# A change to a kernel

A Trainium2 kernel in raw Bass. Each change is traced through the code before it is run; then its result is given, and at the end why.

## The inputs

From the reference program:

~~~python
D_MODEL = 1024
BATCH = 1
SEQ = 512
DEPTH = 2
HEAD_DIM = 64
ATTN_HEADS = 8
ATTN_KV_HEADS = 2
ATTN_GROUP = ATTN_HEADS // ATTN_KV_HEADS
WINDOW = 128
ATTN_BLOCK = 128
ROPE_THETA = 10000.0
RET_HEADS = 4
RET_DK = 64
RET_DV = 64
RET_CHUNK = 128
GLA_HEADS = 4
GLA_DK = 32
GLA_DV = 64
GLA_CHUNK = 64
GLA_GATE_RANK = 16
GLA_GATE_NORMALIZER = 16.0
EPS = 1e-6
ATTN_W = ATTN_HEADS * HEAD_DIM
RET_W = RET_HEADS * RET_DV
GLA_W = GLA_HEADS * GLA_DV
D_MIX = ATTN_W + RET_W + GLA_W
IN_SIZES = (
    ATTN_HEADS * HEAD_DIM, ATTN_KV_HEADS * HEAD_DIM, ATTN_KV_HEADS * HEAD_DIM, ATTN_W,
    RET_HEADS * RET_DK, RET_HEADS * RET_DK, RET_HEADS * RET_DV, RET_W,
    GLA_HEADS * GLA_DK, GLA_HEADS * GLA_DK, GLA_HEADS * GLA_DV, GLA_W,
    GLA_GATE_RANK,
)
D_IN = sum(IN_SIZES)
IN_SPLITS = [int(s) for s in np.cumsum(IN_SIZES)[:-1]]
Q_BLOCK = 128
LN_EPS = 1e-5
RMS_EPS = 1e-5
N_BUCKETS = 32
MAX_DISTANCE = 2048
N_BIAS_COLS = 16
A_HEADS = 4
A_QK = 64
A_V = 128
D_V = 64
def setup_inputs(seed=0):
    out = dict(first_inputs(seed))
    for name, value in second_inputs(seed + 1).items():
        if name != "x":
            out[name + "_2"] = value
    return out
def setup_inputs(seed=0):
    import zlib
    import numpy as np
    out = dict(_drawn_inputs(seed))
    spreads = {}
    factors = {'pre_norm_gain': 3.238,
     'post_norm_gain': 5.763,
     'attn_sinks': 8.0,
     'gla_gate_b': 8.0,
     'gla_norm_gain': 7.901,
     'ev_lambda_2': 3.077,
     'ev_subln_2': 8.0,
     'od_cmp_pe_2': 7.821,
     'od_q_norm_2': 8.0,
     'od_kv_norm_2': 8.0,
     'ffn_conv_b_2': 8.0}
    for name, (base, spread) in spreads.items():
        noise = np.random.default_rng([zlib.crc32(name.encode()), seed]).standard_normal(out[name].shape)
        drawn = base * np.exp(spread * noise) if base else spread * noise
        out[name] = jnp.asarray(drawn.astype(out[name].dtype))
    for name, factor in factors.items():
        out[name] = (out[name] * factor).astype(out[name].dtype)
    return out
~~~

## The kernel

This version passes the check below. Parts that the changes do not touch are left out, as marked.

~~~python
from contextlib import ExitStack
import numpy as np
import concourse.bass as bass
from concourse import mybir
F32 = mybir.dt.float32
F32R = mybir.dt.float32r
I32 = mybir.dt.int32
ACT = mybir.ActivationFunctionType
ALU = mybir.AluOpType
AX = mybir.AxisListType
P = 128
T = 512
B = 128
NB = T // B
D = 1024
KD = D // P
NEG = -1e30
LAYERS = 2
# ... lines 19 to 23 left out
SLOTS = 4
TILE = T * 4
HSPAN = 896
BUCKETS = 32
WIDEST = 1280
NTILES = 34
# ... lines 30 to 38 left out
def constants():
# ... lines 40 to 43 left out
    for n, half in enumerate((32, 16)):
        for m in range(P):
            if m % (2 * half) < half:
                rot[n, m + half, m] = -1
            else:
                rot[n, m - half, m] = 1
    ones = np.ones((P, P))
# ... lines 51 to 57 stand in the diff
    out["mla_rope"] = np.stack([np.cos(ang), np.sin(ang)], 1)
    j, i = np.arange(P)[:, None], np.arange(T)[None]
    gam = 1 - 2.0 ** (-5 - np.arange(4))
    out["decay"] = np.stack([np.where(i >= j, g ** np.maximum(i - j, 0), 0) / 8 for g in gam], 1)
# ... lines 62 to 79 left out
        self.given, self.taken, self.last = {}, {}, None
        self.job = self.seg = self.turn = self.group = self.sq = self.step = 0
        self.emptied = {"act": 0, "dve": 0}
        self.first = self.depth = self.base = 0
    def signals(self, sem):
        self.given[id(sem)] = self.given.get(id(sem), 0) + 1
        self.last = (sem, self.given[id(sem)])
        return sem
    def after(self, sem, n=1):
        self.taken[id(sem)] = self.taken.get(id(sem), 0) + n
        return self.taken[id(sem)]
# ... lines 91 to 97 left out
def build(nc, io, cst, out, stop=None):
    ctx = ExitStack()
    with ctx:
        ends = {"end": -(-nc.sbuf_base // 32) * 32}
# ... lines 102 to 106 left out
        X = sb("X", [KD, T])
        H = sb("H", [KD, T])
        Z = sb("Z", [NTILES, T])
        BIAS = sb("BIAS", [8 * HSPAN])
        RING = sb("RING", [2 * SLOTS, 8, P])
        S = sb("S", [2, WIDEST])
        E = sb("E", [2, WIDEST])
        ends["end"] += 64
        ET = sb("ET", [2, WIDEST // B, B])
        HI = split("HI", 8, ends["E"] + 2 * TILE)
        LO = split("LO", 8, ends["H"])
# ... lines 118 to 123 left out
        MATS = sb("MATS", [8, P])
        SMALL = sb("SMALL", [1000])
# ... lines 126 to 138 left out
        VEC = sb("VEC", [366])
# ... lines 140 to 143 left out
        IDN, ROT64, ROT32, ONES_D, ONES_64, ONES_128, ONES_384, ONES_256 = (MATS[:, i, :] for i in range(8))
# ... lines 145 to 153 left out
        BMOD, LNG, LNB, CONVB = (VEC[:, c0:c0 + a * n].rearrange("p (a k) -> p a k", a=a)
# ... lines 155 to 165 left out
        WINDOW = BIAS[:, 2560:2816]
# ... lines 167 to 169 left out
        ROPE = BIAS[:, 3584:5632].rearrange("p (a t) -> p a t", a=4)
        GK1 = BIAS[:, 5632:6400]
        BFULL4 = BIAS[:, 0:2048].rearrange("p (h x) -> p h x", h=4)
        BD4 = BIAS[:, 3072:5120].rearrange("p (h x) -> p h x", h=4)
        BWIN = BIAS[:, 2048:3072].rearrange("p (h x) -> p h x", h=4)
# ... lines 175 to 181 stand in the diff
        VC = SMALL[0:31, 576:704].rearrange("p (g d) -> p g d", g=2)
        H1 = SMALL[:, 704:828].rearrange("p (h c) -> p h c", h=2)
        GATES = SMALL[:, 860:956]
        SQ4 = S.rearrange("p a t -> p (a t)")[:, 0:2048].rearrange("p (a t) -> p a t", a=4)
        RS4 = ET.rearrange("p a b q -> p (a b q)")[:, 0:2048].rearrange("p (a t) -> p a t", a=4)
        STAT = S.rearrange("p a t -> p (a t)").rearrange("p (a t) -> p a t", a=5)
        SQS, XSUM, SQSUM, MEAN2 = STAT[:, 0:2, :], STAT[:, 2, :], STAT[:, 3, :], STAT[:, 4, :]
        MEAN = STAT[:, 3, :]
# ... lines 190 to 195 stand in the diff
        PRODUCT = BIAS[:, 6144:6656]
        CMPIN = BIAS[:, 0:1984].rearrange("p (a l c) -> p a l c", a=2, l=16)
        def z(i, n=1):
            return Z[:, i, :] if n == 1 else Z[:, i:i + n, :].rearrange("p a t -> p (a t)")
        def ztok(i, tt, c0, n):
# ... lines 201 to 203 left out
        HOT_CUTS = [(c, min(T, VEC_LEN - c)) for c in range(0, VEC_LEN, T)]
        PAIR_S = S.rearrange("p a t -> p (a t)")[:, 0:1542].rearrange("p (r a t) -> p r a t", r=3, a=2)
        E_FLAT = E.rearrange("p a t -> p (a t)")
        PAIR_ET = ET.rearrange("p a b q -> p (a b q)")[:, 1024:2560].rearrange("p (r a b q) -> p r a b q", r=3, a=2, b=2)
        def pair_e(r, a, n):
            return E_FLAT[:, 257 * (2 * r + a):257 * (2 * r + a) + n]
        def spare(name, offset, shape):
            return nc.alloc_sbuf_tensor_at(name, [P] + shape, F32, offset=offset)
        WSPLIT = ends["RING"] + SLOTS * 2 * TILE
        GPROD = [spare("GPROD0", ends["E"] + 1544 * 4, [16, P])[:, :, :], spare("GPROD1", WSPLIT, [16, P])[:, :, :]]
        GK2 = [spare("GKEY0", ends["MROPE"], [8, P])[:, :, :], spare("GKEY1", WSPLIT + 4 * TILE, [8, P])[:, :, :]]
        RET_E = [spare("RETE0", WSPLIT + 4 * TILE, [2, T])[:, :, :], spare("RETE1", WSPLIT + 6 * TILE, [2, T])[:, :, :]]
        GQ_OWN = spare("GQ_OWN", WSPLIT + 6 * TILE, [2, T])
        GQ1, GQ2 = (z(29), GQ_OWN[:, 0, :]), (z(30), GQ_OWN[:, 1, :])
        UNIT_AT, UNIT_BLOCKS = (0, 2560, 3328, 5376, 6912), (3, 0, 2, 1)
        SE = [spare(f"SE{i}", ends["S"] + 4 * UNIT_AT[i], [UNIT_AT[i + 1] - UNIT_AT[i]]) for i in range(4)]
        ET_SLOTS = [spare(f"ETW{i}", WSPLIT + i * TILE, [4, P])[:, :, :] for i in range(8)] \
            + [MROPE[:, i, :].rearrange("p (a q) -> p a q", a=4) for i in range(2)]
        GS, GTMP = [z(31), z(32), z(25), BIAS[:, 6400:6912]], z(33)
        def sem(name):
            return ctx.enter_context(nc.semaphore(name))
        pe_step, act_step, dve_step = sem("pe_step"), sem("act_step"), sem("dve_step")
        pe_met, act_met, dve_met = sem("pe_met"), sem("act_met"), sem("dve_met")
        const_in, x_in, table_out, bias_in, stored = (sem(n) for n in ("const_in", "x_in", "table_out", "bias_in", "stored"))
        sum_ready, mean_ready, msq_ready, mean_sq, var_ready, row_ready, sq_taken, mean_kept = (
            sem(n) for n in ("sum_ready", "mean_ready", "msq_ready", "mean_sq", "var_ready", "row_ready", "sq_taken", "mean_kept"))
        mod_dve = sem("mod_dve")
        first_in, rows_in, c_ready = sem("first_in"), sem("rows_in"), sem("c_ready")
        loaded = [sem(f"loaded{i}") for i in range(SLOTS)]
        mod_loaded = [sem(f"mod_loaded{k}") for k in range(KD)]
        mod_used, mod_rows, mod_columns, hot_in, pos_in, mats_in, mod_rows_dve, mod_added = (
            sem(n) for n in ("mod_used", "mod_rows", "mod_columns", "hot_in", "pos_in", "mats_in", "mod_rows_dve", "mod_added"))
        w_hi, w_split, w_used, hi_ready, lo_ready = (sem(n) for n in ("w_hi", "w_split", "w_used", "hi_ready", "lo_ready"))
        acc_ready, acc_free_act, acc_free_dve = sem("acc_ready"), sem("acc_free_act"), sem("acc_free_dve")
# ... lines 238 to 243 stand in the diff
            sem(f"swa_{n}") for n in ("scores", "free", "max", "exp", "recip", "probs", "turned", "turn_free", "values", "mixed"))
        ret_scores, ret_masked, ret_values, ret_mixed = (sem(f"ret_{n}") for n in ("scores", "masked", "values", "mixed"))
        gla_far, gla_far_free, gla_own, gla_near, gla_weighed, gla_values, gla_mixed, gla_sums = (
            sem(f"gla_{n}") for n in ("far", "far_free", "own", "near", "weighed", "values", "mixed", "sums"))
        conv_ready, gelu_ready, cmp_ready = sem("conv_ready"), sem("gelu_ready"), sem("cmp_ready")
        side_dve, side_act = sem("side_dve"), sem("side_act")
        def cols(w, c0, n, k0=0, nk=KD):
            return (0, n, nk, w[k0 * P:(k0 + nk) * P, c0:c0 + n].rearrange("(k p) n -> p k n", p=P))
        def at(part, d0):
            return (d0,) + part[1:]
        def job(kind, chunks, src, dst, how="copy", by="act", m=P, **more):
            return dict(kind=kind, chunks=chunks, src=src, dst=dst, how=how, by=by, m=m, **more)
        def feat(w, c0, src, dst, m=P, nk=KD, **more):
            chunks = [[cols(w, c0, m, k0, min(8, nk - k0))] for k0 in range(0, nk, 8)]
            return job("F", chunks, src, dst, m=m, **more)
        def followed(jobs, follower):
            got = []
            for n, j in enumerate(jobs):
                got.append(j)
                if n:
                    got.append(follower(jobs[n - 1]))
            got.append(follower(jobs[-1]))
            for n, g in enumerate(got):
# ... lines 267 to 278 stand in the diff
            return HI[:, k, :], LO[:, k, :]
# ... lines 280 to 300 left out
        def between(jobs, others):
# ... lines 302 to 307 left out
            for n, g in enumerate(got):
                if g["kind"] == "C2":
                    g["back"] = n - max(k for k in range(n) if got[k]["kind"] == "C")
                if "of" in g:
                    g["back"] = n - max(k for k in range(n) if got[k] is g["of"])
            return got
        AQ, AK, RQ, RK, AG, RG, GG, GQ, GK, AV, RV, GV, GAT, BT, Q1, Q2, LA, TMP = (
            0, 4, 6, 8, 10, 14, 16, 18, 19, 20, 21, 23, 25, 26, 27, 28, 31, 32)
# ... lines 316 to 330 stand in the diff
            return jobs
        def out_jobs(w, nk, how):
            if how == "copy":
                return [feat(w, 128 * n, src, z(n), nk=nk, n=n) for n in range(KD)]
            return [feat(w, 128 * n, src, X[:, n, :], nk=nk, how="res", by="dve", n=n) for n in range(KD)]
# ... lines 336 to 363 left out
        def cmp_jobs():
            got = []
            for kv in range(2):
                w1 = io["od_cmp_w1_2"][0, kv]
                for h in range(2):
                    got.append(dict(kind="C", by="act", how="gelu", kv=kv, h=h,
                                    chunks=[[cols(w1, 128 * h, P, 0, 8)], [cols(w1, 128 * h, P, 8, 8)]]))
                part = cols(io["od_cmp_w2_2"][0, kv], 0, 64, 0, 2)
                got.append(dict(kind="C2", by="act", how="kct" if kv == 0 else "vc", kv=kv, back=1,
                                chunks=[[part, at(part, 64)] if kv == 0 else [part]]))
# ... lines 374 to 395 left out
        def half(tile, h, t0, n):
            return Z[64 * (h % 2):64 * (h % 2) + 64, tile, t0:t0 + n]
        def hout(tile, h, b):
            return H[64 * (h % 2):64 * (h % 2) + 64, tile, b * B:b * B + B]
        def unit(groups, turns, values, dst, scale, joint=False, diff=False, gates=None, late=False):
# ... lines 401 to 414 left out
        def group(q, k, n, bias, side=False):
# ... lines 416 to 422 left out
        def swa_pairs():
            got = []
            for t in range(4):
                for b in range(NB):
# ... lines 427 to 433 stand in the diff
        MIX_SLOTS = 18
        def block_range(n):
            return range(n // B)
        def even_units():
            got = []
            for h0 in (0, 2):
                for b in UNIT_BLOCKS:
                    n = (b + 1) * B
                    bias = back(BFULL4[:, h0:h0 + 2, :], b * B + 127, n)
# ... lines 443 to 447 left out
            for t in range(2):
                for b in UNIT_BLOCKS:
                    groups, turns, values, c = [], [], [], 0
                    for br, view in ((0, BWIN), (1, BD4), (2, BD16)):
                        k0 = max(0, b - 1) if br == 0 else 0
# ... lines 453 to 463 left out
        def odd_units():
            got = []
            for t in range(4):
                g = t // 2
                for b in UNIT_BLOCKS:
# ... lines 469 to 473 left out
                    bias = back(BFULL8[:, 2 * t:2 * t + 2, :], B * b + 511, n)
# ... lines 475 to 482 left out
                    gates = [GATES[:, b * 24 + br * 8 + 2 * t:b * 24 + br * 8 + 2 * t + 2] for br in range(3)]
                    got.append(unit(groups, [[(a, 0, 31) for a in range(2)]] + fours(turns), values,
                                    H[:, t, b * B:b * B + B], 64 ** -0.5, gates=gates, late=b == 0))
            for t in range(4):
                for b in UNIT_BLOCKS:
# ... lines 488 to 491 left out
                    bias = back(CAUSAL, b * B + 127, n).unsqueeze(1).broadcast_to([P, 2, n])
# ... lines 493 to 557 left out
        def split_chunks():
            c, landed, n_jobs, n_used, got = 0, [0] * SLOTS, 0, 0, []
            for s, l in stages:
                n_jobs += BANKS.get(s, 0)
                for j in jobs_of(s, l):
                    for i, parts in enumerate(j["chunks"]):
                        landed[c % SLOTS] += 16 * len(parts)
                        if j["kind"] == "F":
                            last = i == len(j["chunks"]) - 1
                            n_used += not last
# ... lines 568 to 574 stand in the diff
        C_IN = 16 * 3
        ROWS_IN = 16 * sum(len(g) for g in VECTORS[1:])
        block = ctx.enter_context(nc.Block())
        @block.gpsimd
        def _(pool):
            n_const = [0]
            def load(dst, src):
                n_const[0] += 1
                pool.dma_start(dst, src).then_inc(const_in, 16)
# ... lines 584 to 593 stand in the diff
                load(DECAY, cst["decay"])
                load(UPPER, cst["upper"])
                load(WINDOW, cst["window"])
                load(SUBM, cst["sub"])
                load(HEADS, cst["heads"])
# ... lines 599 to 601 left out
        def _(sp):
            freed = []
            n_jobs, n_split, n_mod = 0, 0, KD + 3
            w_mod = io["w_mod"][0]
            sp.dma_start(XIN[:, 0:2, :], io["x"][0, 0:2 * P, :].rearrange("(b p) n -> p b n", p=P)).then_inc(x_in, 16)
# ... lines 607 to 613 left out
            for s, l in stages:
                js = jobs_of(s, l)
                n_jobs += BANKS.get(s, 0)
                for n, j in enumerate(js):
                    for parts in j["chunks"]:
# ... lines 619 to 623 left out
                        if j["kind"] == "M":
# ... lines 625 to 627 left out
                            continue
                        for d0, m, nk, part in parts:
                            sp.dma_start(RING[:, c % SLOTS, 0:nk, d0:d0 + m], part).then_inc(loaded[c % SLOTS], 16)
                        if j["kind"] == "F":
                            n_split += 1
# ... lines 633 to 639 stand in the diff
                    sp.dma_start(out.rearrange("(b p) n -> p b n", p=P)[:, :, k * P:k * P + 2 * P],
                                 XIN[:, :, k * P:k * P + 2 * P]).then_inc(stored, 16)
                sp.wait_ge(stored, 16 * KD // 2)
        @block.tensor
        def _(pe):
            me = Side()
            mm = nc.tensor.matmul
# ... lines 647 to 650 left out
            def begin(by):
                if me.job >= me.depth:
                    pe.wait_ge(*freed[me.job - me.depth])
# ... lines 654 to 658 left out
            def slot(parts):
                c = at_chunk[0] % SLOTS
                landed[c] += 16 * len(parts)
                pe.wait_ge(loaded[c], landed[c])
                at_chunk[0] += 1
                return RING[:, c], parts[0][2]
# ... lines 665 to 694 left out
            def last_sums(mean, squares):
                if mean:
                    pe.wait_ge(*freed[-1])
                    mm(MEAN_PS, ONES_D, X[:, KD - 1, :], start=False, stop=True).then_inc(me.signals(mean_ready), 1)
                pe.wait_ge(sq_ready, squares + KD)
                mm(MSQ_PS, ONES_D, SQS[:, (KD - 1) % 2, :], start=False, stop=True).then_inc(me.signals(msq_ready), 1)
            def square_sum(k, ring, squares):
                pe.wait_ge(sq_ready, squares + k + 1)
                mm(MSQ_PS, ONES_D, ring[:, k % 2, :], start=(k == 0), stop=(k == KD - 1)) \
                    .then_inc(me.signals(sq_taken if k < KD - 1 else msq_ready), 1)
            def linear(jobs, n_inputs, tail=None, meet=None, lag=LAG, at_step=None, also=None):
                n_taken, jobs = 0, list(jobs)
                if n_inputs > 1 and all(j["kind"] == "F" and j["chunks"][0][0][2] == n_inputs for j in jobs[0:2]):
# ... lines 708 to 713 stand in the diff
                        pe.wait_ge(*freed[me.job - 1 - j["back"]])
                    if j["kind"] == "R":
                        ins = mm(bank, j["rot"], j["of"]["dst"], start=True, stop=True)
                    elif j["kind"] == "V":
                        tile, m = j["of"]["dst"], j["of"].get("m", P)
                        for b in range(NB):
                            ins = nc.tensor.transpose(bank[:, b * m:b * m + m], tile[:, b * B:b * B + B], IDN[0:m, 0:m])
                    elif j["kind"] == "F":
                        k, total = 0, sum(parts[0][2] for parts in j["chunks"])
                        for parts in j["chunks"]:
                            nk, i2 = parts[0][2], at_split[0] % 2
# ... lines 725 to 728 left out
                            for i in range(nk):
                                if meet and j is jobs[0] and k == NF - 4:
                                    pe.wait_ge(act_met, meet)
                                    pe.wait_ge(dve_met, meet)
# ... lines 733 to 738 left out
                                ins = products(bank, i2, i, k, k == total - 1, j["src"])
# ... lines 740 to 745 stand in the diff
                        for a, parts in enumerate(j["chunks"]):
                            w, nk = slot(parts)
                            for i in range(nk):
                                k = 8 * a + i
                                ins = mm(bank[:, 0:62], w[:, i, :], CMPIN[:, j["kv"], k, :], start=(k == 0), stop=(k == 15))
                    elif j["kv"] == 0:
                        w, nk = slot(j["chunks"][0])
                        for i in range(2):
                            ins = mm(bank[:, 0:62], w[:, i, :], H1[:, i, :], start=(i == 0), stop=(i == 1))
                    else:
                        w, nk = slot(j["chunks"][0])
# ... lines 757 to 772 left out
            def attention(units):
# ... lines 774 to 782 left out
                def turn(u, i):
# ... lines 784 to 819 left out
            def swa_lane(l):
# ... lines 821 to 827 left out
                def turn(i):
# ... lines 829 to 851 left out
                for i in range(MIX_SLOTS):
                    if i + 1 < len(todo):
                        scores(i + 1)
                    if 0 <= i - 1 < len(todo):
                        turn(i - 1)
                    if i >= 2:
                        values(i - 2)
# ... lines 859 to 868 stand in the diff
                    bank = begin("act")
                    for a in range(NB):
                        ins = mm(bank[:, a * B:T], z(LA)[:, a * B:a * B + B], UPPER[:, 0:T - a * B], start=(a == 0),
# ... lines 872 to 911 left out
                def far(qb):
                    for jb in range(qb):
                        pe.wait_ge(*used[-2])
                        k0 = (0, 0, 128, 384)[qb] + jb * B
# ... lines 916 to 1104 left out
        def _(act):
# ... lines 1106 to 1109 left out
            def take():
                me.emptied_by("act")
                act.wait_ge(acc_ready, me.job)
                return PS[:, me.bank(), :]
            def square(dst, src, k, used):
                if k >= 2:
                    act.wait_ge(*used)
                fn(dst, src, ACT.Square).then_inc(me.signals(sq_ready), 1)
            def rstd(dst, src, eps):
                fn(dst, src, ACT.Ln, bias=eps).then_inc(me.signals(act_step), 1)
                act.wait_ge(*me.last)
                fn(dst, dst, ACT.Exp, scale=-0.5).then_inc(me.signals(rstd_ready), 1)
            def shifted(tiles, bias, split=True):
                for k, t in enumerate(tiles):
                    act.wait_ge(normed, me.after(normed))
# ... lines 1125 to 1131 stand in the diff
                        act.wait_ge(normed, me.after(normed))
                    fn(HI[:, k, :], t, ACT.Copy).then_inc(me.signals(hi_ready), 1)
            def hankel(view, vec, c0, start):
# ... lines 1135 to 1138 left out
            n_bias, n_hi, at_split, chunks = [0], [0], [0], split_chunks()
            def weights(upto):
                while n_hi[0] < min(upto, len(chunks)):
                    raw, landed, _, _ = chunks[n_hi[0]]
                    act.wait_ge(*landed)
                    if n_hi[0] >= 2:
                        act.wait_ge(*chunks[n_hi[0] - 2][3])
                    fn(WHI[n_hi[0] % 2][:, 0:raw.shape[1], :], raw, ACT.Copy).then_inc(w_hi, 1)
                    n_hi[0] += 1
            def gelu(n):
# ... lines 1149 to 1155 stand in the diff
                for i, j in enumerate(jobs):
                    if late is not None and 2 <= i < 2 + KD:
                        shifted_late(i - 2, *late)
                    for _ in j["chunks"] if j["kind"] == "F" else []:
                        at_split[0] += 1
# ... lines 1161 to 1166 stand in the diff
                        me.emptied_by(j["by"])
                        if tail is not None and j["kind"] == "F":
                            if j["n"] == KD - 1:
                                act.preload_act_table(ACT.Ln)
                            act.wait_ge(acc_free_dve, me.emptied["dve"])
# ... lines 1172 to 1176 left out
                    how, m = j["how"], j.get("m", P)
                    if tail is not None:
                        square(SQS[:, j["n"] % 2, :], bank, j["n"], (sq_used, reused(tail, j["n"])))
                    if how == "copy" and "scale" in j:
# ... lines 1181 to 1186 stand in the diff
                        fn(j["dst"][0:64, :], bank[0:64, :], ACT.Copy).then_inc(me.signals(act_step), 1)
                        fn(j["dst"][64:128, 0:T - 1], bank[64:128, 1:T], ACT.Copy).then_inc(me.signals(acc_free_act), 1)
                    elif how == "sigmoid":
                        fn(j["dst"], bank[0:m, :], ACT.Sigmoid).then_inc(me.signals(acc_free_act), 1)
                    elif how == "turned":
                        fn(j["to"], bank[:, 0:j["to"].shape[1]], ACT.Copy).then_inc(me.signals(acc_free_act), 1)
                    elif how == "gelu":
                        act.wait_ge(*me.last)
                        fn(H1[:, j["h"], :], bank[:, 0:62], ACT.Gelu_apprx_tanh).then_inc(me.signals(acc_free_act), 1)
                    elif how == "kct":
                        fn(KCT, bank[:, 0:62], ACT.Copy).then_inc(me.signals(acc_free_act), 1)
                    elif how == "vc":
                        fn(VC, bank[0:31, 0:128].rearrange("p (g d) -> p g d", g=2), ACT.Copy) \
                            .then_inc(me.signals(acc_free_act), 1)
# ... lines 1201 to 1393 left out
            for n_met, (s, l) in enumerate(stages, 1):
# ... lines 1395 to 1405 left out
                if s == "mod":
# ... lines 1407 to 1424 left out
                    for group in VECTORS[1:]:
                        c0, n = group[0][0], sum(n for _, n, _ in group)
# ... lines 1427 to 1488 left out
                if s != "mix":
                    act.wait_ge(pe_met, n_met)
                    act.wait_ge(dve_met, n_met)
        @block.vector
        def _(dve):
            me = Side()
            tt, ts, stt = nc.vector.tensor_tensor, nc.vector.tensor_scalar, nc.vector.scalar_tensor_tensor
            def take():
                me.emptied_by("dve")
                dve.wait_ge(acc_ready, me.job)
                return PS[:, me.bank(), :]
            def rope(j):
                bank, d = take(), j["of"]["dst"]
                dve.wait_ge(*me.last)
                tt(RT, bank, j["sin"], ALU.mult).then_inc(me.signals(acc_free_dve), 1)
                dve.wait_ge(*me.last)
# ... lines 1505 to 1510 stand in the diff
                tt(SQSUM, SQS[:, 0, :] if n == 2 else SQSUM, SQS[:, (n - 1) % 2, :], ALU.add) \
# ... lines 1512 to 1517 left out
            def centred(k):
                dve.wait_ge(*me.last)
                tt(X[:, k, :], X[:, k, :], MEAN, ALU.subtract).then_inc(me.signals(dve_step), 1)
            def low(k, t, bias):
                dve.wait_ge(hi_ready, me.after(hi_ready))
                if bias is None:
                    tt(LO[:, k, :], t, HI[:, k, :], ALU.subtract).then_inc(me.signals(lo_ready), 1)
# ... lines 1525 to 1536 left out
            n_lo, at_split, chunks = [0], [0], split_chunks()
            def weights(upto):
                while n_lo[0] < min(upto, len(chunks)):
                    raw, i2 = chunks[n_lo[0]][0], n_lo[0] % 2
                    nk = raw.shape[1]
# ... lines 1542 to 1544 left out
            def linear(jobs, l, tail=None, hold=False):
                n, upto = 0, at_split[0] + sum(len(j["chunks"]) for j in jobs if j["kind"] == "F") if hold else len(chunks)
                weights(at_split[0] + 1)
                for j in jobs:
# ... lines 1549 to 1553 left out
                    if j["kind"] == "C" and j["kv"] == 0 and j["h"] == 0:
                        dve.wait_ge(acc_free_act, me.emptied["act"])
                        dve.wait_ge(bias_in, BIAS_IN["odd_in"])
                        for kv in range(2):
                            for g in range(2):
# ... lines 1559 to 1561 left out
                                tt(CMPIN[:, kv, :, 31 * g:31 * g + 31], win,
                                    PLACE[:, kv, :].unsqueeze(2).broadcast_to([P, 16, 31]), ALU.add) \
# ... lines 1564 to 1571 stand in the diff
                            tap = [CONVW[:, l, i, a:a + 1] for i in range(3)] + [CONVB[:, l, a:a + 1]]
                            dve.wait_ge(*me.last)
                            ts(c, g[:, 2:T + 2], tap[2], tap[3], ALU.mult, ALU.add).then_inc(me.signals(dve_step), 1)
                            dve.wait_ge(*me.last)
                            stt(c, g[:, 1:T + 1], tap[1], c, ALU.mult, ALU.add).then_inc(me.signals(dve_step), 1)
                            dve.wait_ge(*me.last)
                            stt(c, g[:, 0:T], tap[0], c, ALU.mult, ALU.add).then_inc(me.signals(conv_ready), 1)
# ... lines 1579 to 1663 left out
            def swa_lane(l):
# ... lines 1665 to 1680 left out
                for i in range(MIX_SLOTS):
                    if i < len(todo):
                        scaled(i)
                    yield
                    if i < len(todo):
# ... lines 1686 to 1697 stand in the diff
                    dve.wait_ge(*me.last)
                    stt(z(TMP), z(LA), -1.0, z(LA), ALU.mult, ALU.max).then_inc(me.signals(gla_to_act), 1)
                    dve.wait_ge(*me.last)
                    ts(z(LA), z(LA), 0.0, None, ALU.min).then_inc(me.signals(dve_step), 1)
                def log_decays():
                    dve.wait_ge(gla_act, me.after(gla_act))
                    dve.wait_ge(*me.last)
                    tt(z(LA), z(LA), z(TMP), ALU.subtract).then_inc(me.signals(gla_to_pe), 1)
# ... lines 1706 to 1715 left out
                def decays():
# ... lines 1717 to 1725 left out
                    k0 = 0
# ... lines 1727 to 1733 left out
                def decayed():
# ... lines 1735 to 1738 left out
                    k0 = 0
# ... lines 1740 to 1772 left out
                def weigh(qb):
# ... lines 1774 to 1787 left out
                    tt(GS[qb], GS[qb], GTMP, ALU.add).then_inc(me.signals(gla_weighed), 1)
                def modulated(g):
                    quads, layer, n0 = GROUPS[l][g]
# ... lines 1791 to 1797 stand in the diff
                gate_logits()
# ... lines 1799 to 1873 left out
            def angles():
# ... lines 1875 to 1877 left out
                for n in range(2):
# ... lines 1879 to 1894 left out
                    ts(c, c, float(np.pi / 2), None, ALU.add).then_inc(me.signals(side_dve if n else dve_step), 1)
            for n_met, (s, l) in enumerate(stages, 1):
                me.begins(*((1, 7) if s == "mix" else (2, 6) if s == "mod" else (4 if s in LINEAR or s == "even_sub" else 2,)))
                if s == "mod":
                    me.emptied_by("act")
                    nc.vector.memset(ONE, 1.0).then_inc(me.signals(dve_step), 1)
                    nc.vector.memset(SEL, 0.0).then_inc(me.signals(dve_step), 1)
# ... lines 1902 to 1907 stand in the diff
                    dve.wait_ge(*me.last)
                    nc.vector.memset(TABLE[32:33, :], NEG).then_inc(me.signals(side_dve), 1)
                    for k in range(KD):
                        bank = take()
                        nc.vector.tensor_copy(X[:, k, :], bank).then_inc(me.signals(acc_free_dve), 1)
# ... lines 1913 to 1971 left out
                else:
                    if s == "up":
                        dve.wait_ge(*me.last)
                        nc.vector.memset(GPAD[:, :, 0:2], 0.0).then_inc(me.signals(dve_step), 1)
# ... lines 1976 to 1981 stand in the diff
                                stt(H[:, k, :], X[:, k, :], GA[:, k:k + 1], RS, ALU.mult, ALU.mult) \
# ... lines 1983 to 2046 left out
def kernel(**inputs):
# ... lines 2048 to 2050 left out
    arrays, io, cst = {}, {}, {}
    for name in _INS:
        a = np.ascontiguousarray(inputs[name])
        arrays["in_" + name] = a
        io[name] = nc.dram_tensor("in_" + name, a.shape, mybir.dt.from_np(a.dtype), kind="ExternalInput").ap()
    for name, a in constants().items():
        arrays["cst_" + name] = a
        cst[name] = nc.dram_tensor("cst_" + name, a.shape, F32, kind="ExternalInput").ap()
# ... lines 2059 to 2062 left out
~~~

## The check

Each version is built for the chip and then run in the instruction-level simulator with its race detector on. The run must end, and the outputs must be finite and agree with the reference within bounds. A version can fail by a data race, a semaphore race, a deadlock, NaN or inf, wrong values, a read of memory that it has not written, or a refusal by the build. The simulator fills memory that was never written with NaN and refuses most reads of bytes that still belong to an earlier tile.

## Change 1, to the kernel above

~~~diff
--- before.py
+++ after.py
@@ -51,7 +51,8 @@
     pair = np.kron(np.eye(2), np.ones((64, 64))) / 64
     out["mats"] = np.stack([eye, rot[0], rot[1], ones / 1024, pair, ones / 128, ones / 384, ones / 256], 1)
     p = np.arange(P)
-    freq = np.stack([10000.0 ** (-(p % 32) * 2 / 64), 1 / 10000.0 ** ((p % 32) / 31), np.zeros(P) + (p >= 31)], 1)
+    sign = np.where(p % 64 < 32, -1, 1)
+    freq = np.stack([sign * 10000.0 ** (-(p % 32) * 2 / 64), sign / 10000.0 ** ((p % 32) / 31), np.zeros(P) + (p >= 31)], 1)
     out["freq"] = freq
     inv = (f(10000.0) ** (-np.arange(16, dtype=f) / f(16))).astype(f)[p % 16]
     ang = (np.arange(T, dtype=f)[None] * inv[:, None]).astype(f).astype(np.float64)
@@ -175,7 +176,7 @@
         BD16 = BIAS[:, 5120:7168].rearrange("p (h x) -> p h x", h=4)
         BFULL8 = BIAS[:, :].rearrange("p (h x) -> p h x", h=8)
         TABLE = SMALL[0:33, 0:16]
-        GWB = [SMALL[0:17, 32 + 128 * l:160 + 128 * l] for l in range(LAYERS)]
+        GWB = [SMALL[:, 32 + 128 * l:160 + 128 * l] for l in range(LAYERS)]
         LAMP = SMALL[:, 600:856]
         CAUSAL = SMALL[:, 0:512]
         KCT = SMALL[:, 512:574]
@@ -190,6 +191,7 @@
         SQM2 = STAT[:, 2:5:2, :]
         MEAN_PS, MSQ_PS = PS[:, 4, :], PS[:, 5, :]
         RT = S[:, 1, 512:1024]
+        HALVES = [STAT[:, i, :] for i in range(4)]
         GPAD = S[:, 0, 0:1032].rearrange("p (a t) -> p a t", a=2)
         GELUED = S[:, 1, 0:1024].rearrange("p (a t) -> p a t", a=2)
         CONVED = E[:, 0, 0:1024].rearrange("p (a t) -> p a t", a=2)
@@ -238,6 +240,7 @@
         at_scores, at_free, at_max, at_exp, at_probs, at_turned, at_turn_free, at_values, at_mixed = (
             sem(f"at_{n}") for n in ("scores", "free", "max", "exp", "probs", "turned", "turn_free", "values", "mixed"))
         sq_ready, sq_used, rstd_ready, normed = sem("sq_ready"), sem("sq_used"), sem("rstd_ready"), sem("normed")
+        halves_used, gates_open, x_shifted = sem("halves_used"), sem("gates_open"), sem("x_shifted")
         gla_to_act, gla_to_pe, gla_act = sem("gla_to_act"), sem("gla_to_pe"), sem("gla_act")
         keys_to_exp, keys_exp, keys_ready = (sem(n) for n in ("keys_to_exp", "keys_exp", "keys_ready"))
         swa_scores, swa_free, swa_max, swa_exp, swa_recip, swa_probs, swa_turned, swa_turn_free, swa_values, swa_mixed = (
@@ -267,12 +270,17 @@
                 if "of" in g:
                     g["back"] = n - max(k for k in range(n) if got[k] is g["of"])
             return got
+        def quarters(w, c0, m, dst, reads, **more):
+            return job("G", [[cols(w, c0, m)]], None, dst, m=m, reads=reads, **more)
         def turned_jobs(jobs):
             return followed(jobs, lambda j: dict(kind="V", chunks=[], of=j, by="act", how="turned",
                                                  to=j.get("to", j["dst"])))
         def twice(w, c0, src, dst, **more):
             part = cols(w, c0, 64)
             return job("F", [[part, at(part, 64)]], src, dst, **more)
+        def turned_halves(jobs, cos, sin):
+            return followed([dict(j, how="halves") for j in jobs],
+                            lambda j: dict(kind="N", chunks=[], of=j, cos=cos, sin=sin, by="dve", how="turn"))
         def with_rope(jobs, rot, cos, sin):
             return followed(jobs, lambda j: dict(kind="R", chunks=[], of=j, rot=rot, cos=cos, sin=sin, by="dve"))
         def src(k):
@@ -316,15 +324,15 @@
         RET_SQ, RET_RS, GLA_SQ, GLA_RS = Z[:, RQ:RQ + 2, :], Z[:, RK:RK + 2, :], Z[:, Q1:Q1 + 2, :], Z[:, GQ:GQ + 2, :]
         def first_jobs(l):
             w = io["w_in"][l]
-            jobs = with_rope([feat(w, 128 * i, src, z(AQ + i)) for i in range(4)]
-                             + [twice(w, 512 + 64 * g, src, z(AK + g)) for g in range(2)],
-                             ROT64, ROPE[:, 0, :], ROPE[:, 1, :])
-            jobs += with_rope([feat(w, 1280 + 128 * i, src, z(RQ + i)) for i in range(4)],
-                              ROT64, ROPE[:, 2, :], ROPE[:, 3, :])
+            jobs = turned_halves([feat(w, 128 * i, src, z(AQ + i)) for i in range(4)]
+                                 + [feat(w, 512, src, z(AK), swapped=z(AK + 1))], ROPE[:, 0, :], ROPE[:, 1, :])
+            jobs += turned_halves([feat(w, 1280 + 128 * i, src, z(RQ + i)) for i in range(4)],
+                                  ROPE[:, 2, :], ROPE[:, 3, :])
             jobs += turned_jobs([feat(w, 640, src, z(AV))] + [feat(w, 1792 + 128 * i, src, z(RV + i)) for i in range(2)]
                                 + [feat(w, 2560 + 128 * i, src, z(GV + i)) for i in range(2)])
             jobs += [feat(w, 2304, src, z(GQ), scale=32 ** -0.5), feat(w, 2432, src, z(GK))]
-            jobs += [feat(w, 3072, src, Z[0:16, GAT, :], m=16)]
+            jobs += [quarters(w, 3072, 16, z(GAT), [x[:, k, :].bitcast(F32) for x in (HI, LO) for k in range(KD)],
+                              how="gates", l=l)]
             jobs += [feat(w, 768 + 128 * i, src, z(AG + i), how="silu") for i in range(4)]
             jobs += [feat(w, 2048 + 128 * i, src, z(RG + i), how="silu") for i in range(2)]
             jobs += [feat(w, 2816 + 128 * i, src, z(GG + i), how="silu") for i in range(2)]
@@ -427,7 +435,7 @@
                     k0 = max(0, b - 1)
                     n = (b + 1 - k0) * B
                     got.append(dict(t=t, b=b, n=n, q=[half(AQ + t, h, b * B, B) for h in range(2)],
-                                    k=[half(AK + t // 2, h, k0 * B, n) for h in range(2)], bias=WINDOW[:, 2 * B - n:2 * B],
+                                    k=[half(AK + (t // 2 + h) % 2, h, k0 * B, n) for h in range(2)], bias=WINDOW[:, 2 * B - n:2 * B],
                                     values=[ztok(AV, kb, 64 * (t // 2), 64) for kb in range(k0, b + 1)]))
             return got
         RET_STEPS = [(t, jb) for t in range(2) for jb in range(NB)]
@@ -568,7 +576,7 @@
                             got.append((RING[:, c % SLOTS, 0:parts[0][2], :], (loaded[c % SLOTS], landed[c % SLOTS]), c,
                                         (acc_ready, n_jobs + 1) if last else (w_used, n_used)))
                         c += 1
-                    n_jobs += j["kind"] != "M"
+                    n_jobs += j["kind"] not in ("M", "N")
             return got
         N_CONST = [0]
         BIAS_IN = {"even_mix": 16 * 4, "odd_in": 16 * 6, "odd_up": 16 * 6, "odd_mix": 16 * 7}
@@ -584,10 +592,12 @@
             pool.dma_start(HOT, cst["onehot"]).then_inc(hot_in, 16)
             pool.dma_start(TABLE[0:32, :], io["rel_bias_2"]).then_inc(hot_in, 16)
             pool.wait_ge(pe_met, 1)
+            pool.wait_ge(dve_met, 1)
             with nc.allow_non_contiguous_dma(reason="small operands, a feature to a partition"):
                 for l in range(LAYERS):
                     load(SINKS[:, 8 * l:8 * l + 8], io["attn_sinks"][l].partition_broadcast(P))
-                    load(GWB[l][0:16, :], io["gla_gate_w"][l])
+                    for a in range(4):
+                        load(GWB[l][32 * a:32 * a + 16, :], io["gla_gate_w"][l])
                     load(GWB[l][16:17, :], io["gla_gate_b"][l:l + 1])
                     for a in range(2):
                         load(GLAG[64 * a:64 * a + 64, l:l + 1], io["gla_norm_gain"][l].rearrange("(p o) -> p o", o=1))
@@ -633,7 +643,7 @@
                             freed.append((w_split, n_split))
                         else:
                             freed.append((acc_ready, n_jobs + 1))
-                    n_jobs += j["kind"] != "M"
+                    n_jobs += j["kind"] not in ("M", "N")
             if not stop:
                 for k in range(0, KD, 2):
                     sp.wait_ge(row_ready, k + 2)
@@ -708,6 +718,8 @@
                     first_two(jobs[0:2], n_inputs, lag, at_step, also)
                     n_taken, jobs = n_inputs, jobs[2:]
                 for j in jobs:
+                    if j["kind"] == "N":
+                        continue
                     bank = begin(j["by"])
                     m = j.get("m", P)
                     if "back" in j:
@@ -740,6 +752,15 @@
                                 k += 1
                             if k < total:
                                 ins.then_inc(me.signals(w_used), 1)
+                    elif j["kind"] == "G":
+                        w, nk = slot(j["chunks"][0])
+                        if s == "odd_in":
+                            pe.wait_ge(x_shifted, 2 * KD)
+                        n = len(j["reads"])
+                        for k0 in range(0, n, 4):
+                            for q in range(4):
+                                ins = mm(bank[32 * q:32 * q + m, :], w[:, (k0 + q) % nk, 0:m], j["reads"][k0 + q],
+                                         start=(k0 == 0), stop=(k0 == n - 4))
                     elif j["kind"] == "C":
                         if j["kv"] == 0 and j["h"] == 0:
                             pe.wait_ge(cmp_ready, me.after(cmp_ready))
@@ -859,10 +880,9 @@
                     yield
             def state_lane(l):
                 def gate_logits():
-                    pe.wait_ge(gla_to_pe, me.after(gla_to_pe))
                     bank = begin("dve")
                     for tt in range(NB):
-                        ins = mm(bank[:, tt * B:tt * B + B], Z[0:17, GAT, tt * B:tt * B + B], GWB[l], start=True, stop=True)
+                        ins = mm(bank[:, tt * B:tt * B + B], Z[:, GAT, tt * B:tt * B + B], GWB[l], start=True, stop=True)
                     done(ins)
                 def running_sums():
                     pe.wait_ge(gla_to_pe, me.after(gla_to_pe))
@@ -1125,7 +1145,7 @@
                     fn(HI[:, k, :] if split else t, t, ACT.Identity, bias=bias(k), scale=1.0).then_inc(me.signals(hi_ready), 1)
             def shifted_late(k, n, lows):
                 act.wait_ge(lo_ready, lows + k + 1)
-                fn(X[:, k, :], X[:, k, :], ACT.Identity, bias=LNB[:, n, k:k + 1], scale=1.0).then_inc(me.signals(act_step), 1)
+                fn(X[:, k, :], X[:, k, :], ACT.Identity, bias=LNB[:, n, k:k + 1], scale=1.0).then_inc(me.signals(x_shifted), 1)
             def inputs(tiles, added=False, first=0):
                 for k, t in enumerate(tiles, first):
                     if added:
@@ -1149,7 +1169,7 @@
                 act.wait_ge(conv_ready, n_gelu[0] + 1)
                 n_gelu[0] += 1
                 fn(GELUED[:, n % 2, :], CONVED[:, n % 2, :], ACT.Gelu_apprx_tanh).then_inc(me.signals(gelu_ready), 1)
-            n_gelu = [0]
+            n_gelu, n_halves = [0], [0]
             def linear(jobs, l, tail=None, late=None, hold=False):
                 n, upto = 0, at_split[0] + sum(len(j["chunks"]) for j in jobs if j["kind"] == "F") if hold else len(chunks)
                 weights(at_split[0] + 1)
@@ -1161,6 +1181,8 @@
                         m = at_split[0]
                         if m < len(chunks) and chunks[m][2] - chunks[m - 1][2] <= SLOTS:
                             weights(min(m + 1, upto))
+                    if j["kind"] == "N":
+                        continue
                     if j["by"] != "act":
                         if j["how"] == "gate" if j["kind"] == "F" else False:
                             gelu(n - 1)
@@ -1181,6 +1203,20 @@
                         fn(j["dst"], bank[0:m, :], ACT.Copy, scale=j["scale"]).then_inc(me.signals(acc_free_act), 1)
                     elif how == "copy":
                         fn(j["dst"], bank[0:m, :], ACT.Copy).then_inc(me.signals(acc_free_act), 1)
+                    elif how == "halves":
+                        if n_halves[0] >= 4:
+                            act.wait_ge(halves_used, n_halves[0] - 3)
+                        to = HALVES[n_halves[0] % 4]
+                        n_halves[0] += 1
+                        for q in range(4):
+                            other = 32 * (q ^ 1)
+                            fn(to[32 * q:32 * q + 32, :], bank[other:other + 32, :], ACT.Copy).then_inc(me.signals(act_step), 1)
+                        fn(j["dst"], bank, ACT.Copy).then_inc(me.signals(acc_free_act), 1)
+                    elif how == "gates":
+                        act.wait_ge(gates_open, j["l"] + 1)
+                        for q in range(4):
+                            r = slice(32 * q, 32 * q + m)
+                            fn(j["dst"][r, :], bank[r, :], ACT.Copy).then_inc(me.signals(act_step if q < 3 else acc_free_act), 1)
                     elif how == "silu":
                         fn(j["dst"], bank, ACT.Silu).then_inc(me.signals(acc_free_act), 1)
                     elif how == "shift":
@@ -1505,6 +1541,21 @@
                 tt(d, d, j["cos"], ALU.mult).then_inc(me.signals(dve_step), 1)
                 dve.wait_ge(*me.last)
                 tt(d, d, RT, ALU.add).then_inc(me.signals(dve_step), 1)
+            def turned_by_halves(j):
+                d, to = j["of"]["dst"], HALVES[n_halves[0] % 4]
+                n_halves[0] += 1
+                dve.wait_ge(acc_free_act, j["of"]["evicted"])
+                dve.wait_ge(*me.last)
+                tt(to, to, j["sin"], ALU.mult).then_inc(me.signals(dve_step), 1)
+                tt(d, d, j["cos"], ALU.mult).then_inc(me.signals(dve_step), 1)
+                dve.wait_ge(*me.last)
+                if "swapped" in j["of"]:
+                    for a in range(2):
+                        r, o = slice(64 * a, 64 * a + 64), slice(64 - 64 * a, 128 - 64 * a)
+                        tt(j["of"]["swapped"][o, :], d[r, :], to[r, :], ALU.add).then_inc(me.signals(dve_step), 1)
+                    dve.wait_ge(*me.last)
+                tt(d, d, to, ALU.add).then_inc(me.signals(halves_used), 1)
+            n_halves = [0]
             def squared(n, squares):
                 dve.wait_ge(sq_ready, squares + n)
                 dve.wait_ge(*me.last)
@@ -1564,8 +1615,12 @@
                                     .then_inc(me.signals(cmp_ready if kv + g == 2 else dve_step), 1)
                     if tail is not None and j["kind"] == "F" and j["n"] >= 2:
                         squared(j["n"], tail)
+                    if j["kind"] == "N":
+                        turned_by_halves(j)
+                        continue
                     if j["by"] != "dve":
                         me.emptied_by(j["by"])
+                        j["evicted"] = me.emptied["act"]
                         if j["how"] == "conv":
                             dve.wait_ge(acc_free_act, me.emptied["act"])
                             g, c, a = GPAD[:, n % 2, :], CONVED[:, n % 2, :], j["j"]
@@ -1686,12 +1741,6 @@
                         recips(i)
                     yield
             def state_lane(l):
-                def gate_input():
-                    nc.vector.tensor_copy(GTMP[0:16, :], z(GAT)[0:16, :]).then_inc(me.signals(dve_step), 1)
-                    dve.wait_ge(*me.last)
-                    nc.vector.memset(z(GAT)[0:32, :], 1.0).then_inc(me.signals(dve_step), 1)
-                    dve.wait_ge(*me.last)
-                    nc.vector.tensor_copy(z(GAT)[0:16, :], GTMP[0:16, :]).then_inc(me.signals(gla_to_pe), 1)
                 def gate_logits():
                     bank = take()
                     nc.vector.tensor_copy(z(LA), bank).then_inc(me.signals(acc_free_dve), 1)
@@ -1791,7 +1840,6 @@
                     dve.wait_ge(mod_columns, 16 + group_count(l, g))
                     m, b = (x[:, n0:n0 + 4 * quads].rearrange("p (j n) -> p n j", n=4) for x in (MOD[layer], BMOD[:, layer, :]))
                     tt(m, PS[:, 7, 0:4 * quads].rearrange("p (n j) -> p n j", j=quads), b, ALU.add).then_inc(me.signals(mod_added), 1)
-                gate_input()
                 yield
                 masked(0)
                 yield
@@ -1902,6 +1950,7 @@
                     dve.wait_ge(*me.last)
                     for j in range(4):
                         nc.vector.memset(SEL[32 * j:32 * j + 1, j:j + 1], 1.0).then_inc(me.signals(dve_step), 1)
+                    nc.vector.memset(SMALL[:, 32:288], 0.0).then_inc(me.signals(dve_step), 1)
                     nc.vector.memset(EPS6, 1e-6).then_inc(me.signals(dve_step), 1)
                     nc.vector.memset(EPS5, 1e-5).then_inc(me.signals(dve_step), 1)
                     dve.wait_ge(hot_in, 32)
@@ -1976,6 +2025,7 @@
                     if s in ("odd_in", "odd_up"):
                         dve.wait_ge(bias_in, BIAS_IN[s])
                     if s == "proj":
+                        nc.vector.memset(z(GAT), 1.0).then_inc(me.signals(gates_open), 1)
                         for k in range(KD + 1):
                             if k < KD:
                                 dve.wait_ge(*me.last)
~~~

### Trace

1. Hunks in order.
- `freq` columns 0 and 1 gain a sign, -1 where p%64 < 32.
- `GWB` widens to 128 partitions.
- `HALVES` are STAT rows 0 to 3.
- Three semaphores: `halves_used`, `gates_open`, `x_shifted`.
- `quarters` (kind G) and `turned_halves` (kind N) appear; `first_jobs` uses them, with one K tile plus a swapped copy.
- `swa_pairs` indexes K by (t//2 + h) % 2.
- Both chunk counters skip N.
- Pool also waits `dve_met` 1, and loads the gate weight four times per layer.
- PE skips N, runs G, and drops one `gla_to_pe` wait.
- `shifted_late` signals `x_shifted`.
- ACT gets `halves` and `gates`; DVE gets `turned_by_halves`.
- `gate_input` goes; memsets of SMALL[:, 32:288] and z(GAT) come.

2. Rotation sign. The old `rot[n, m + half, m] = -1` for the first half gave out[m] = -x[m+32]·sin. The new `other = 32 * (q ^ 1)` puts bank rows 32..63 in rows 0..31, and the reverse. With the angle negated in rows 0..31 and 64..95, sin is negated and cos is unchanged: -x[m+32]·sin again; rows 32..63 get +x[m-32]·sin. Does the angle reduction accept negative angles? The printed `ts(c, c, float(np.pi / 2), None, ALU.add)` is all that shows; lines 1879 to 1894 are left out. Residual risk, no shown fault.

3. K layout. `feat(w, 512, ...)` gives z(6) = [g0; g1]. Swapped, a=0: r = 0:64, o = 64:128, so z(7) lower = g0; a=1 puts g1 in z(7) upper. For t=0, h=0: tile 6 upper, g0. h=1: tile 7 lower, g0. For t=2, h=0: tile 7 upper, g1; h=1: tile 6 lower, g1. All four are right. Each add reads `d[r]` and `to[r]`, which start on the same partition, so the Trainium skill's VectorE warning on two SBUF inputs in different quadrants does not apply.

4. HALVES ring. Nine jobs per layer. n=0..3 do not wait; n=4 waits `halves_used` 1, which N0 gives; n=8 waits 5. Layer 1 begins at n=9 and waits 6, already met by 9. DVE uses the same n%4 sequence. The order from `followed` is j0, j1, N0, j2, N1, so ACT at j4 needs N0, which DVE reaches after j1: no cycle. `evicted` is set on the very dict that N's `of` holds, since the comprehension list is passed once, and DVE passes j0 before N0. The four quarter copies precede the copy that increments `acc_free_act`; ScalarE is strict FIFO, so that count covers them.

5. DVE order inside N. Two products on `to` and `d` run unordered on disjoint bytes; `dve.wait_ge(*me.last)` then waits for the second `dve_step` count, which includes the first. The two swapped adds only read `d` and `to`; another wait stands before `d` is overwritten. The last add signals `halves_used`, so ACT reuse follows the last read of `to`.

6. Does HALVES meet live data in S? STAT rows 0 and 1 are SQS, 2 XSUM, 3 SQSUM/MEAN. The first eviction waits `acc_ready` for a job that needs all eight HI and LO tiles, which follow the H products, the rstd and the squared sums. RT spans S flat 1792:2304, but this job list has no R left. At the end ACT waits `dve_met`, closing the other direction.

7. Bank counts. PE, ACT and DVE all skip N before `begin` or `emptied_by`; `split_chunks` and SP both use `not in ("M", "N")`. V's `back` comes from its own `followed` call, with no N between. G falls into SP's else branch, `(acc_ready, n_jobs + 1)`, and holds its ring slot until its bank is done. G adds a chunk index but no split. ACT at GK splits AG0's chunk, distance 2, within SLOTS; SP needs chunk c-4 freed, an earlier value job. No stall.

8. G numbers. `reads` is HI0..7, LO0..7. k0 = 0: q=0..3 multiply w[0..3] with HI0..3 into rows 0, 32, 64, 96, each starting its group. k0 = 4: HI4..7 with w[4..7]. k0 = 8: index 8%8 = 0, LO0..3. k0 = 12: LO4..7, stop. Each quarter holds part of (HI+LO)·w, and their sum is the whole. Four open groups share a bank; the Trainium skill's PSUM page makes zero regions bank × quadrant, and lets different column tiles write one bank together. All K are 128 rows, so there are no differing row tiles. Operands are raw float32 weights and HI/LO bitcast to F32, so dtypes agree. ACT copies only rows 32q..32q+15, all written.

9. LO is placed at `ends["H"]`; does G then read spoiled tiles? `low` writes LO in place over H, and the same tiles feed the following silu jobs, so they stay live.

10. Gate contraction. z(25) is 1.0 everywhere but the four 16-row strips. GWB has the weight in each strip, bias in row 16 and zero in the rest from `memset(SMALL[:, 32:288], 0.0)`. Result: sum of quarters times weight, plus bias once; rows 48, 80 and 112 contribute 1·0. Without the memset those rows would be unwritten, so its order matters: Pool's new `pool.wait_ge(dve_met, 1)` puts the DMAs behind it. The loads hit rows 0:16, 32:48, 64:80, 96:112 and 16, disjoint. TABLE stops at column 16. Whether another view lies in SMALL 32:288, partitions 17 up, is in left-out lines. DVE's mod stage shows no wait on those later loads, so the extra wait shows no cycle.

11. z(GAT) order. DVE memsets at proj and increments `gates_open` to 1, then 2; ACT waits `j["l"] + 1`, for both layers. It follows the preceding stage meet. PE reads it in mix, like AQ and LA's neighbours also evicted by ACT in proj; the PE stage-meet lines are unseen.

12. Removed handshake. `gate_input` gave one `gla_to_pe`; `gate_logits` on PE took one through `after`. Both go, so the next pair (`log_decays` and `running_sums`) moves down together. The retained `yield` keeps DVE's lane steps, and GTMP loses only its scratch use.

13. `x_shifted`: `signals` still records `me.last`, so ACT's own waits follow the new semaphore. G's `odd_in` wait is not reached, as `quarters` is called only in `first_jobs`. `s` comes from the stage loop, left out on PE.

14. Weighing. Layout, counters and orders all agree. The riskiest new access is PE's 128-row read of GWB and z(GAT); the zero memset with Pool's `dve_met` wait, and `gates_open`, close it. What remains is unseen: angle reduction for negative values and other views in SMALL. The forecast is a pass.

Verdict before the run: it passes the check (chance of passing: 79 in 100).

### Result

The version passed the check. It also gave the right result on a Trainium2 chip.

## Why change 1 passed

A near version read memory that it had not written, or went out of bounds:

~~~text
RuntimeError: Attempt to read data for sbuf tensor HI32_70 (id: 27) accessed memory that's potentially conflicting with
  - HI_57 (line 107, 
~~~

From that version to this one:

~~~diff
--- before.py
+++ after.py
@@ -212,5 +212,4 @@
         def spare(name, offset, shape):
             return nc.alloc_sbuf_tensor_at(name, [P] + shape, F32, offset=offset)
-        HI32 = spare("HI32", ends["E"] + 2 * TILE, [8, T])
         WSPLIT = ends["RING"] + SLOTS * 2 * TILE
         GPROD = [spare("GPROD0", ends["E"] + 1544 * 4, [16, P])[:, :, :], spare("GPROD1", WSPLIT, [16, P])[:, :, :]]
@@ -333,5 +332,5 @@
                                 + [feat(w, 2560 + 128 * i, src, z(GV + i)) for i in range(2)])
             jobs += [feat(w, 2304, src, z(GQ), scale=32 ** -0.5), feat(w, 2432, src, z(GK))]
-            jobs += [quarters(w, 3072, 16, z(GAT), [HI32[:, k, :] for k in range(KD)] + [H[:, k, :] for k in range(KD)],
+            jobs += [quarters(w, 3072, 16, z(GAT), [x[:, k, :].bitcast(F32) for x in (HI, LO) for k in range(KD)],
                               how="gates", l=l)]
             jobs += [feat(w, 768 + 128 * i, src, z(AG + i), how="silu") for i in range(4)]
~~~

The easiest place to break was the new gate job's reading of its inputs. It multiplies by `[x[:, k, :].bitcast(F32) for x in (HI, LO) for k in range(KD)]`, that is, by the same tensors that ACT writes (`fn(HI[:, k, :], ...)`) and DVE writes (`LO[:, k, :]`, in `low`), viewed as F32.

The near version instead placed a second tensor on those bytes: `HI32 = spare("HI32", ends["E"] + 2 * TILE, [8, T])`, the same offset as `HI = split("HI", 8, ends["E"] + 2 * TILE)`. The message names that pair, HI32 against HI: bytes written as HI were read through another tensor, and the simulator refused the read. The rule comes from the message and the check's text, by which the simulator refuses most reads of bytes that belong to another tile. A bitcast stays in the owning tensor, so the read is allowed.

For the low half the near version read `H[:, k, :]` while LO lies at `ends["H"]`. The printed message shows only HI; whether H alone would have been refused is not run.

The values rest on all sixteen products: four quarters with weights `(k0 + q) % nk`, summed by the gate weight repeated at rows 32a.

The trace in hindsight. The forecast was right. Steps 8 and 9 decided the matter on values: weights w[0..7] meet HI0..7 and then LO0..7, as recounted. They checked that dtypes agree and that the tiles stay live, but did not ask under which tensor name the bytes were written, which is what the near version failed on.

False, step 3: the K tiles are not z(6) and z(7). `AK` is 4, so they are z(4) and z(5); z(6) and z(7) belong to `RQ`. The choice of halves is right all the same, since it uses only `AK` and `AK + 1`.

False, step 10: a view over SMALL 32:288 is not only in left-out lines. `CAUSAL = SMALL[:, 0:512]` is printed and covers those columns on all partitions; only when it is filled is left out.

False, step 11: "LA's neighbours also evicted by ACT in proj". `LA` is 31, and the jobs of `first_jobs` write no tile above `GAT`, 25; the neighbour `TMP`, 32, is written by DVE's `stt(z(TMP), z(LA), -1.0, z(LA), ALU.mult, ALU.max)` in mix.

Steps 2, 10 and 11 rested on left-out lines: angle reduction, when SMALL's other views are filled, PE's stage meets. The pass settles these doubts for the simulator, and the chip run gave the right result.

To carry over. When a matmul is changed to read an existing buffer at another dtype, check that it uses a bitcast of the tensor that was written, not a second tensor placed at the same offset.
